# A change to a kernel

A Trainium2 kernel in raw Bass. Each change is traced through the code before it is run; then its result is given, and at the end why.

## The inputs

From the reference program:

~~~python
D_MODEL = 1024
BATCH = 1
SEQ = 256
DEPTH = 4
GRID_W = 64
CTX_LEN = 256
N_MIXERS = 3
N_CONV_LAYERS = (DEPTH + 2) // 3
N_SSM_LAYERS = (DEPTH + 1) // 3
N_ATTN_LAYERS = DEPTH // 3
DEEPNORM_ALPHA = (2 * DEPTH) ** 0.25
DEEPNORM_BETA = (8 * DEPTH) ** -0.25
LN_EPS = 1e-5
RMS_EPS = 1e-6
CONV_WIDTH = 31
SSM_D_INNER = 2 * D_MODEL
SSM_HEAD_DIM = 64
SSM_HEADS = SSM_D_INNER // SSM_HEAD_DIM
SSM_GROUPS = 8
SSM_HPG = SSM_HEADS // SSM_GROUPS
SSM_STATE = 128
SSM_CONV_WIDTH = 5
SSM_CHUNK = 128
SSM_BC = SSM_GROUPS * SSM_STATE
SSM_XBC = SSM_D_INNER + 2 * SSM_BC
SSM_IN = SSM_D_INNER + SSM_XBC + 2 * SSM_HEADS
ATTN_HEAD_DIM = 64
ATTN_HEADS = D_MODEL // ATTN_HEAD_DIM
ATTN_KV_HEADS = 4
ATTN_Q_PER_KV = ATTN_HEADS // ATTN_KV_HEADS
ATTN_QKV = (ATTN_HEADS + 2 * ATTN_KV_HEADS) * ATTN_HEAD_DIM
ATTN_BLOCK = 128
ROPE_THETA = 10000.0
FFN_HIDDEN = -(-8 * D_MODEL // (3 * 256)) * 256
F32 = jnp.float32
kernel_name = "hybrid_conv_ssd_gqa_diffusion_trunk"
~~~

The reference program's inputs, by name, type and shape:

~~~text
x: float32 [1, 256, 1024]
c: float32 [1, 1024]
ctx: float32 [1, 256, 1024]
c_ctx: float32 [1024]
ada_w: float32 [4, 1024, 6144]
ada_b: float32 [4, 6144]
ln_mix_g: float32 [4, 1024]
ln_mix_b: float32 [4, 1024]
ln_ffn_g: float32 [4, 1024]
ln_ffn_b: float32 [4, 1024]
ffn_w1: float32 [4, 1024, 2816]
ffn_w3: float32 [4, 1024, 2816]
ffn_w2: float32 [4, 2816, 1024]
conv_pw1_w: float32 [2, 1024, 2048]
conv_pw1_b: float32 [2, 2048]
conv_dw_w: float32 [2, 31, 1024]
conv_dw_b: float32 [2, 1024]
conv_norm_g: float32 [2, 1024]
conv_norm_b: float32 [2, 1024]
conv_pw2_w: float32 [2, 1024, 1024]
conv_pw2_b: float32 [2, 1024]
ssm_in_w: float32 [1, 1024, 6208]
ssm_conv_w: float32 [1, 5, 4096]
ssm_conv_b: float32 [1, 4096]
ssm_a_log: float32 [1, 64]
ssm_dt_bias: float32 [1, 64]
ssm_d: float32 [1, 32]
ssm_norm_g: float32 [1, 2048]
ssm_out_w: float32 [1, 2048, 1024]
attn_qkv_w: float32 [1, 1024, 1536]
attn_q_norm: float32 [1, 64]
attn_k_norm: float32 [1, 64]
attn_out_w: float32 [1, 1024, 1024]
~~~

## The kernel

This version passes the check below. Parts that the changes do not touch are left out, as marked.

~~~python
from contextlib import ExitStack
import numpy as np
import concourse.bass as bass
from concourse import mybir
F32 = mybir.dt.float32
F32R = mybir.dt.float32r
ALU = mybir.AluOpType
ACT = mybir.ActivationFunctionType
P = 128
D = 1024
KT = D // P
SEG = 256
N = 2 * SEG
DEPTH = 4
MIX, FFN = 0, 1
ALPHA = (2 * DEPTH) ** 0.25
# ... lines 17 to 21 left out
HT = FH // P
FG = HT // 2
# ... lines 24 to 32 left out
CONV_LAYERS, SSM_LAYER, ATTN_LAYER = (0, 3), 1, 2
# ... lines 34 to 37 left out
FFN_UNITS = 4 * FG + 2 * FG
# ... lines 39 to 42 left out
UNITS = ffn_base(DEPTH - 1) + FFN_UNITS
NORMS = [("conv", 0), (MIX, 0), (FFN, 0), (MIX, 1), (FFN, 1), (MIX, 2), (FFN, 2), ("conv", 3), (MIX, 3), (FFN, 3)]
OPERANDS = [((MIX, 0), 8), (("conv", 0), 8), ((FFN, 0), 8), ((MIX, 1), 8), (("ssm", 1), 16), ((FFN, 1), 8), ((MIX, 2), 8),
            (("attn", 2), 8), ((FFN, 2), 8), ((MIX, 3), 8), (("conv", 3), 8), ((FFN, 3), 8)]
X_BASE = {key: sum(n for _, n in OPERANDS[:i]) for i, (key, _) in enumerate(OPERANDS)}
def params():
    at, out = 0, {}
    for name, width in (
        [(f"ln_{w}_{s}{L}", KT) for L in range(DEPTH) for w in ("mix", "ffn") for s in "gb"]
        + [(f"{name}{j}", width) for j in range(2) for name, width in
           (("pw1_b", 2 * KT), ("dw", KT * (TAPS + 1)), ("cn_g", KT), ("cn_b", KT), ("pw2_b", KT))]
        + [("ada_b", DEPTH * 96), ("sconv", 32 * (CW + 1)), ("snorm", 16), ("sskip", 16), ("dt_b", 1), ("a_log", 1),
# ... lines 55 to 64 left out
def program(nc, xT, condT, par_d, cst_d, adaw, wstream, out_d, layers=DEPTH):
    root = ExitStack()
    with root:
# ... lines 68 to 72 left out
        xh = sb("xh", [P, KT, N], F32R)
# ... lines 74 to 155 left out
        x_ready = sem("x_ready")
# ... lines 157 to 171 left out
        xf_ready = sem("xf_ready")
# ... lines 173 to 227 left out
        q_ready = sem("q_ready")
        sc_done = sem("sc_done")
        mx_ready = sem("mx_ready")
        ex_ready = sem("ex_ready")
        pr_ready = sem("pr_ready")
        ptr_done = sem("ptr_done")
        pt_ready = sem("pt_ready")
        pv_done = sem("pv_done")
        STATES = ((6, 0), (6, 1), (7, 0), (3, 0), (3, 1), (7, 1))
        def unit_done(n):
            return 2 + n + 1
        def segs(L):
            return (0, 1) if L < ATTN_LAYER else (1,)
        def first(L):
            return segs(L)[0] * SEG
        def tok(L):
            return slice(first(L), N)
        WIDE = ffn_base(ATTN_LAYER)
        def ring(n):
            return 2 if n < WIDE else 4
        def split_slot(n):
            u = (n - WIDE) % 4
            if n < WIDE or u < 2:
                return wh[:, n % 2, :], wl[:, n % 2, :]
            at = HT * SEG + (u - 2) * UNIT
            return hidh[:, at:at + UNIT], hidl[:, at:at + UNIT]
        def col(name, k, width=1):
            at = PAR[name][0]
            return par[:, at + k:at + k + width]
        def modc(L, m, k, c):
            at = (m * KT + k) * 2 + c
            return mod[:, L % 2, at:at + 1]
        def half(a):
# ... lines 261 to 266 stand in the diff
        def _(sp):
            sp.dma_start(condraw[:, :, :], condT).then_inc(cond_landed, 16)
            for c in range(EARLY):
                sp.dma_start(ada_early[:, c, :, :], adaw[c, :, :, :]).then_inc(early_landed[c], 16)
                if c == 0:
                    sp.dma_start(cst[:, :], cst_d[:, 0:NCST]).then_inc(par_landed, 16)
                    sp.dma_start(par[:, :], par_d).then_inc(par_landed, 16)
            sp.dma_start(h[:, :, :], xT).then_inc(h_landed, 16)
            def load(n, slot, split=None):
                if split is not None:
                    sp.wait_ge(split_ready, split)
                sp.dma_start(raw[:, slot, :], wstream[n, :, :]).then_inc(raw_landed[slot], 16)
            for slot in range(4):
                load(slot, slot)
            whole = used - used % 4
            with sp.Fori(1, whole // 4) as i:
                for slot in range(4):
                    load(i * 4 + slot, slot, i * 4 + (slot - 3))
            for n in range(whole, used):
                load(n, n % 4, n - 3)
            for k in range(KT):
                sp.wait_ge(h_ready, k + 1)
                if layers == DEPTH:
                    sp.dma_start(out_d[:, k, :], h[:, k, SEG:N]).then_inc(out_landed, 16)
                else:
                    sp.dma_start(out_d[:, k, :], h[:, k, :]).then_inc(out_landed, 16)
            sp.wait_ge(out_landed, 16 * KT)
        @block.gpsimd
        def _(pool):
            pool.memset(credit[:, 0:1], 0.0).then_inc(split_free, 2)
            def low_part(base, g=0):
                hi, lo = split_slot(base)
                pool.wait_ge(hi_ready, g * 4 + base + 1)
                pool.tensor_tensor(lo, raw[:, base % 4, :], hi.bitcast(F32), ALU.subtract).then_inc(split_ready, 1)
            for a, b in ((0, min(WIDE, used)), (WIDE, used)):
                if b - a >= 8:
                    with pool.Fori(0, (b - a) // 4) as i:
# ... lines 304 to 309 left out
        def _(act):
# ... lines 311 to 317 left out
            def high_part(base, g=0, stride=4):
                hi, _ = split_slot(base)
                n = g * stride + base
                act.wait_ge(raw_landed[base % 4], g * (4 * stride) + 16 * (base // 4 + 1))
                back = 2 if base < WIDE + 2 else 4
                act.wait_ge(split_free, n + (3 - back))
                act.activation(hi, raw[:, base % 4, :], ACT.Copy).then_inc(hi_ready, 1)
            def high_parts(a, b):
                b = min(b, used)
                for a, b in ((a, min(b, WIDE)), (max(a, WIDE), b)):
                    if b - a >= 8:
                        with act.Fori(0, (b - a) // 4) as i:
                            for c in range(4):
                                high_part(a + c, i)
                        a += (b - a) // 4 * 4
                    for n in range(a, b):
                        high_part(n)
# ... lines 335 to 354 left out
                act.activation(rs[:, tok(L)], rs[:, tok(L)], ACT.Exp, scale=-0.5).then_inc(rstd_ready, 1)
            def post_norm(L, which, a, end):
                li = NORMS.index((which, L))
                src = lambda m: h[:, m, tok(L)]
                act.preload_act_table_set("natural_log_exp_and_others")
                early = end if end <= WIDE else end + 2
                high_parts(a, early)
                squares(which, L, src, range(4))
                high_parts(early, early + 1)
                squares(which, L, src, range(4, KT))
                inverse_deviation(which, L)
                final = which == FFN and L == layers - 1
                def next_residual(k):
                    act.wait_ge(x_ready, x0 + k + 1)
                    act.activation(h[:, k, tok(L)], h[:, k, tok(L)], ACT.Identity, scale=affine[:, 32 + k:33 + k],
                                   bias=affine[:, 40 + k:41 + k]).then_inc(ah_ready, 1)
                if final:
                    for k in range(KT):
                        act.wait_ge(u_ready, KT * li + k + 1)
                        act.activation(src(k), src(k), ACT.Identity, scale=col(f"ln_ffn_g{L}", k),
                                       bias=col(f"ln_ffn_b{L}", k)).then_inc(h_ready, 1)
                    return
                x0 = X_BASE[(FFN, L) if which == MIX else (MIX, L + 1)]
                for k in range(KT):
                    act.wait_ge(u_ready, KT * li + k + 1)
                    for c in segs(L):
                        t = slice(c * SEG, (c + 1) * SEG)
                        ins = act.activation(act_tmp[:, k % 2, t], h[:, k, t], ACT.Identity,
                                             scale=affine[:, 2 * k + c:2 * k + c + 1],
                                             bias=affine[:, 16 + 2 * k + c:17 + 2 * k + c])
                    ins.then_inc(xf_ready, 1)
                    if k >= 1:
# ... lines 387 to 398 stand in the diff
                            act.wait_ge(cpair_done[L], g + 1)
                        else:
                            act.wait_ge(split_free, unit_done(mix_base(L) + g * 4 + 3))
                        act.wait_ge(cpair_free[L], g * 2 + p + 1)
                        act.activation(act_tmp[:, p, tok(L)], bank[2 * p + 1][:, tok(L)], ACT.Sigmoid,
                                       bias=par[:, bass.ds(g * 2 + (PAR[f"pw1_b{j}"][0] + KT + p), 1)]
                                       ).then_inc(cgate_done[L], 1)
                    high_part(mix_base(L) + ring(mix_base(L)) + 3, g)
                    for p in range(2):
                        act.wait_ge(cpair_free[L], g * 2 + p + 3)
                        for i in range(PE_TAPS[L]):
                            w = par[:, bass.ds(g * (2 * (TAPS + 1)) + (p * (TAPS + 1) + PAR[f"dw{j}"][0] + i), 1)]
                            ins = act.activation(diag[:, p, i, :], cst[:, 0:P], ACT.Copy, scale=w)
                        ins.then_inc(diag_ready[L], 1)
                    if L == 0:
                        for i in range(2):
# ... lines 415 to 420 stand in the diff
                squares("conv", L, lambda m: cz[:, m * n:(m + 1) * n], range(KT))
                inverse_deviation("conv", L)
                act.preload_act_table_set("silu_and_others")
                for m in range(KT):
                    act.wait_ge(u_ready, KT * li + m + 1)
                    z = cz[:, m * n:(m + 1) * n]
                    act.activation(z, z, ACT.Silu, scale=col(f"cn_g{j}", m), bias=col(f"cn_b{j}", m)
                                   ).then_inc(silu_ready, 1)
                lead = mix_base(L) + 16 + ring(mix_base(L))
                if L == 0:
                    high_parts(lead, lead + 2)
                    act.wait_ge(mod_done, 1)
                    first_residual()
                    lead += 2
                post_norm(L, MIX, lead, ffn_base(L))
            def ffn(L):
                act.preload_act_table_set("silu_and_others")
                lead = ring(ffn_base(L))
                if L + 1 < layers:
                    c0 = CHUNKS * (L + 1)
                    if L > 0:
# ... lines 442 to 449 stand in the diff
                        load_ada(g + (c0 + 1), 1, g * 2 + (2 * c0 + 2))
                    high_part(ffn_base(L) + lead + 2, g)
                    for p in range(2):
                        if p == 0:
                            act.wait_ge(pair_done[L], g + 1)
                        else:
                            act.wait_ge(split_free, unit_done(ffn_base(L) + g * 4 + 3))
                        act.wait_ge(pair_free[L], g * 2 + p + 1)
# ... lines 458 to 463 stand in the diff
                act.wait_ge(split_free, unit_done(n))
                if role < 2:
                    act.activation(zs[:, role, :], bank[role][:, :], ACT.Silu).then_inc(proj_read, 1)
                else:
                    r = role - 2
                    act.activation(xraw[:, r, :, 2:2 + SEG], half(bank[r % 2][:, :]), ACT.Copy).then_inc(proj_read, 1)
            def ssm_silu(g, par, r):
                act.wait_ge(conv_done, g * 4 + r + 1)
                act.activation(xc[:, par, r, :], tmp[:, r % 2, :], ACT.Silu).then_inc(xc_ready, 1)
            def ssm_group(it, gg):
                g = it * 2 + gg
                last = isinstance(it, int) and gg == 1
                base = mix_base(SSM_LAYER) + 7 + 6 * gg
                def decay(n):
                    act.wait_ge(seg_ready, g * 8 + n + 1)
                    act.activation(seg[:, n % 3, :], seg[:, n % 3, :], ACT.Exp).then_inc(seg_exp, 1)
                    if n >= 2:
                        act.wait_ge(yh_done, g * 8 + n - 1)
                    act.activation(act_tmp[:, n % 2, :], bank[(2, 4, 5)[n % 3]][:, :], ACT.Exp).then_inc(e_ready, 1)
                def unit(role):
                    if last and role > 1:
                        return
                    r = role if last else (role - 2) % 6
                    ssm_project(it * 12 + (5 + 6 * gg + r), role)
                    high_part(base + r, it, 12)
                def silu(r):
                    if not last:
                        ssm_silu(g + 1, 1 - gg, r)
                unit(2)
                unit(3)
                decay(0)
# ... lines 495 to 507 stand in the diff
                decay(7)
                unit(1)
# ... lines 510 to 524 stand in the diff
                    for rows, end in ((slice(0, 32), (c + 1) * CH - 1), (slice(32, 64), c * CH)):
# ... lines 526 to 537 stand in the diff
                ssm_group(GROUPS // 2 - 1, 0)
                ssm_group(GROUPS // 2 - 1, 1)
                act.preload_act_table_set("natural_log_exp_and_others")
                act.wait_ge(yg_ready, 2 * GROUPS)
                def squares_of(g):
                    if g >= 2:
                        act.wait_ge(gsq_used, g - 1)
                    for e in range(2):
                        act.activation(gsq[:, g % 2, e, :], yall[:, (2 * g + e) * N:(2 * g + e + 1) * N], ACT.Square
                                       ).then_inc(gsq_ready, 1)
                squares_of(0)
                for g in range(GROUPS):
                    if g + 1 < GROUPS:
                        squares_of(g + 1)
                    act.wait_ge(gsq_used, g + 1)
                    if g >= 2:
                        act.wait_ge(grs_used, g - 1)
                    act.activation(grs[:, g % 2, :], bank[4 + g % 2][:, :], ACT.Ln, scale=4.0, bias=col("eps_rms", 0))
                    act.drain()
                    act.activation(grs[:, g % 2, :], grs[:, g % 2, :], ACT.Exp, scale=-0.5).then_inc(grs_ready, 1)
                    if g:
                        high_part(b + 50 + g)
                post_norm(SSM_LAYER, MIX, b + 58, b + 65)
            def attn_mixer():
                b = mix_base(ATTN_LAYER)
# ... lines 563 to 569 stand in the diff
                            act.wait_ge(qkv_done, g * 3 + t + 1)
                        else:
                            act.wait_ge(split_free, unit_done(b + g * 4 + 3))
                        dst, src = to(i, t)
                        act.activation(dst, src, ACT.Copy).then_inc(qkv_free, 1)
                    high_part(b + 5, g)
                copy_out(0, 0, lambda i, t: (kv[:, t, :], bank[t][:, :]))
                with act.Fori(0, 2) as i:
                    copy_out(i + 1, i, lambda i, t: (q[:, bass.ds(i * (4 * SEG) + t * SEG, SEG)], bank[t][:, SEG:N]))
                def head_scales(c0, src):
                    for e in range(2):
                        act.activation(act_tmp[:, e, :], src(e), ACT.Square).then_inc(hsq_ready, 1)
                    for e in range(2):
                        act.wait_ge(hms_done, c0 + e + 1)
                        act.activation(rsh[:, e, :], bank[4 + e][:, :], ACT.Ln, bias=col("eps_rms", 0))
                    act.drain()
                    for e in range(2):
                        act.activation(rsh[:, e, :], rsh[:, e, :], ACT.Exp, scale=-0.5).then_inc(hrs_ready, 1)
                    act.wait_ge(hn_ready, c0 + 2)
                head_scales(0, lambda e: kv[:, 2 + e, :])
                with act.Fori(0, 2) as i:
                    head_scales(i * 2 + 2, lambda e: q[:, bass.ds(i * (4 * SEG) + e * N, N)])
                def numerators(t, s):
                    act.wait_ge(mx_ready, t + 1)
                    act.activation(prob[:, s % 4, :], bank[s % 4][:, :], ACT.Exp, scale=0.125,
                                   bias=asm_[:, s % 4, 1:2], accum_out=asm_[:, s % 4, 2:3]).then_inc(ex_ready, 1)
                def steps(it, last):
                    for s in range(8):
                        if not (last and s == 7):
                            numerators(it * 8 + s + 1, s + 1)
                        act.wait_ge(ptr_done, it * 8 + s + 1)
                        act.activation(pT[:, s % 2, :], bank[4 + s % 2][:, :], ACT.Copy).then_inc(pt_ready, 1)
                numerators(0, 0)
                with act.Fori(0, 3) as it:
                    steps(it, False)
                steps(3, True)
                post_norm(ATTN_LAYER, MIX, b + 14, WIDE)
# ... lines 607 to 613 left out
            for L in range(layers):
                if L in CONV_LAYERS:
                    conv_mixer(L)
                elif L == SSM_LAYER:
# ... lines 618 to 622 left out
        def _(pe):
# ... lines 624 to 645 left out
            def out_product(n0, L, operand):
                for s in range(2):
                    for ku in range(4):
                        n = n0 + 4 * s + ku
                        if s == 1 and ku == 3:
                            moments(L, MIX, False)
# ... lines 652 to 655 left out
                        if s == 1 and ku == 0:
                            shift(L, MIX)
                moments(L, MIX, True)
            def shift(L, which):
                pe.wait_ge(zsum_ready, 2 * L + which + 1)
                pe.matmul(bank[0][:, tok(L)], meanm[:, 1, :], part[0][:, tok(L)], start=True, stop=True
                          ).then_inc(shift_done, 1)
            def moments(L, which, late):
                i = 2 * L + which
# ... lines 665 to 706 left out
            def conv_mixer(L):
                def project(g, before_unit=lambda ku: None):
                    def before(t):
                        if t % 2 == 0:
                            pe.wait_ge(cpair_free[L], g * 2 + t // 2 + 1)
                    for ku in range(4):
                        before_unit(ku)
                        four_tiles(g * 4 + (mix_base(L) + ku), mix_base(L) + ku, x_tiles(tok(L), ku), bank[0:4], tok(L),
                                   ku == 0, ku == 3, [None, cpair_done[L], None], before if ku == 0 else None,
                                   X_BASE[MIX, L] + 2 * ku)
# ... lines 717 to 732 left out
                project(0)
                with pe.Fori(0, 3) as g:
                    project(g + 1, lambda ku: late_modulation(g, ku))
# ... lines 736 to 745 left out
            def ffn(L):
# ... lines 747 to 749 left out
                with pe.Fori(0, FG) as g:
                    for ku in range(4):
                        four_tiles(g * 4 + (ffn_base(L) + ku), ffn_base(L) + ku, x_tiles(tok(L), ku), bank[0:4], tok(L),
                                   ku == 0, ku == 3, [None, pair_done[L], None], before if ku == 0 else None,
                                   X_BASE[FFN, L] + 2 * ku)
# ... lines 755 to 758 left out
                if L + 1 < layers:
                    ada_rows(CHUNKS * (L + 1) + FG)
                    ada_columns(CHUNKS * (L + 1) + FG)
                n0 = ffn_base(L) + 4 * FG
# ... lines 763 to 766 left out
                for s in range(2):
# ... lines 768 to 770 left out
                    def unit(ku, j, start, last):
                        four_tiles(n0 + FG * s + ku, n0 + FG * s + j, [hid(ku * 2), hid(ku * 2 + 1)], banks, tok(L),
# ... lines 773 to 775 left out
                    if s == 1:
                        shift(L, FFN)
                    with pe.Fori(0, (FG - 3) // 4) as i:
                        for j in range(1, 5):
                            unit(i * 4 + j, j, False, False)
                    for j in range(1 + (FG - 3) // 4 * 4, FG - 1):
                        unit(j, j, False, False)
                    if s == 1:
                        moments(L, FFN, False)
                    pe.wait_ge(hid_ready[L], HT)
                    unit(FG - 1, FG - 1, False, True)
                moments(L, FFN, True)
            def one_tile(q, slot, to, first=False):
                n = q + mix_base(SSM_LAYER)
                pe.wait_ge(split_ready, n + 1)
                for k in range(KT):
                    w = slice(k * P, (k + 1) * P)
                    if first:
                        pe.wait_ge(x_ready, X_BASE[MIX, SSM_LAYER] + k + 1)
# ... lines 795 to 799 left out
            def ssm_group(it, gg):
                g = it * 2 + gg
                last = isinstance(it, int) and gg == 1
# ... lines 803 to 805 left out
                def unit(role):
# ... lines 807 to 811 left out
                    one_tile(q, (mix_base(SSM_LAYER) + 5 + 6 * gg + r) % 2, bank[r % 2])
# ... lines 813 to 878 left out
            def ssm_mixer():
                t = lambda i: yall[0:64, i * N:(i + 1) * N]
                for q in range(5):
# ... lines 882 to 885 left out
                    one_tile(q, (mix_base(SSM_LAYER) + q) % 2, bank[(q + 1) % 2], q == 0)
# ... lines 887 to 894 left out
                with pe.Fori(0, GROUPS // 2 - 1) as it:
# ... lines 896 to 899 left out
                n0 = mix_base(SSM_LAYER) + 49
# ... lines 901 to 911 left out
                for s in range(2):
                    for ku in range(8):
                        if s == 0 and ku + 1 < GROUPS:
                            group_square(ku + 1)
                        if s == 1 and ku == 7:
                            moments(SSM_LAYER, MIX, False)
                        pe.wait_ge(x_ready, X_BASE["ssm", SSM_LAYER] + 2 * ku + 2)
                        n = n0 + 8 * s + ku
                        four_tiles(n, n, [x16(2 * ku), x16(2 * ku + 1)], bank[4 * s:4 * s + 4], tok(SSM_LAYER), ku == 0,
                                   ku == 7, [y_done] * 3)
                        if s == 1 and ku == 0:
                            shift(SSM_LAYER, MIX)
                moments(SSM_LAYER, MIX, True)
            def attn_mixer():
                L = ATTN_LAYER
                b = mix_base(L)
                def group(g, cols):
                    def before(t):
                        pe.wait_ge(qkv_free, g * 4 + t + 1)
                    for ku in range(4):
                        four_tiles(g * 4 + (b + ku), b + ku, x_tiles(cols, ku), bank[0:4], cols, ku == 0, ku == 3,
                                   [qkv_done] * 3, before if ku == 0 else None, X_BASE[MIX, L] + 2 * ku)
                group(0, slice(0, N))
                with pe.Fori(0, 2) as i:
                    group(i + 1, slice(SEG, N))
# ... lines 937 to 954 left out
                with pe.Fori(0, 2) as i:
# ... lines 956 to 989 left out
                with pe.Fori(0, 3) as it:
# ... lines 991 to 998 left out
            for L in range(layers):
                if L in CONV_LAYERS:
                    conv_mixer(L)
                elif L == SSM_LAYER:
# ... lines 1003 to 1007 left out
        def _(dve):
# ... lines 1009 to 1036 left out
            def fold_affine(L, which):
                nl, m = (L, 3) if which == MIX else (L + 1, 0)
                g, b = (col(f"ln_{lname(which)}_{x}{L}", 0, KT) for x in "gb")
# ... lines 1040 to 1048 left out
                if which == FFN and nl in CONV_LAYERS:
# ... lines 1050 to 1073 left out
            def post_norm(L, which, n_sweep):
                li = NORMS.index((which, L))
                src = lambda m: h[:, m, tok(L)]
                final = which == FFN and L == layers - 1
                dve.wait_ge(ah_ready, KT * (2 * L + which) + KT)
                def residual_sum(m, done=None):
                    s, t = divmod(m, 4)
                    if t < 3:
                        dve.wait_ge(y_done, 6 * (2 * L + which) + 3 * s + t + 1)
                    else:
                        dve.wait_ge(split_free, unit_done(n_sweep[s]))
                    for c in segs(L):
                        u = slice(c * SEG, (c + 1) * SEG)
                        ins = dve.scalar_tensor_tensor(h[:, m, u], bank[m][:, u], modc(L, 3 * which + 2, m, c),
# ... lines 1088 to 1092 left out
                i2 = 2 * L + which
# ... lines 1094 to 1105 left out
                if not final:
                    fold_affine(L, which)
                dve.wait_ge(shift_done, li + 1)
                for m in range(4):
                    dve.tensor_tensor(src(m), src(m), bank[0][:, tok(L)], ALU.subtract).then_inc(d_ready, 1)
                dve.scalar_tensor_tensor(p(1), bank[0][:, tok(L)], -4.0, p(0), ALU.mult, ALU.add).then_inc(dsum_ready, 1)
                square_sum(0)
                for m in range(4, KT):
                    dve.tensor_tensor(src(m), src(m), bank[0][:, tok(L)], ALU.subtract)
                square_sum(1)
                dve.drain()
                residual_sum(4, d_ready)
                residual_sum(5, d_ready)
                dve.drain()
                dve.tensor_tensor(p(0), src(4), src(5), ALU.add).then_inc(dsum_ready, 1)
                residual_sum(6, d_ready)
                square_sum(2)
                residual_sum(7, d_ready)
                dve.drain()
                dve.tensor_tensor(p(1), src(6), src(7), ALU.add).then_inc(dsum_ready, 1)
                square_sum(3)
                deviations(which, L, src)
                if not final:
                    nxt = L + (which == FFN)
                    if which == MIX:
                        dve.memset(credit[:, 2:3], 0.0).then_inc(pair_free[nxt], 2)
                    elif nxt in CONV_LAYERS:
                        dve.memset(credit[:, 2:3], 0.0).then_inc(cpair_free[nxt], 2)
                    elif nxt == ATTN_LAYER:
                        dve.memset(credit[:, 2:3], 0.0).then_inc(qkv_free, 4)
                def low(k):
                    dve.wait_ge(xf_ready, xf_before + k + 1)
                    dve.tensor_tensor(xl[:, k, tok(L)], act_tmp[:, k % 2, tok(L)], xh[:, k, tok(L)].bitcast(F32),
                                      ALU.subtract).then_inc(x_ready, 1)
# ... lines 1140 to 1158 stand in the diff
                lo = segs(L)[0]
                dve.memset(vbuf[:, :, :, 0:PAD], 0.0)
                dve.memset(vbuf[:, :, :, PAD + SEG:VW], 0.0)
                dve.memset(credit[:, 3:4], 0.0).then_inc(taps_done[L], 2)
                n = N - first(L)
                z = lambda m: cz[:, m * n:(m + 1) * n]
                def pair(g, last, counted):
                    for p in range(2):
                        m = g * 2 + p
                        dve.wait_ge(cgate_done[L], m + 1)
                        dve.wait_ge(taps_done[L], m + 1)
                        dve.scalar_tensor_tensor(
                            vbuf[:, p, lo:2, PAD:PAD + SEG], half(bank[2 * p][:, :])[:, lo:2, :],
                            par[:, bass.ds(m + PAR[f"pw1_b{j}"][0], 1)], half(act_tmp[:, p, :])[:, lo:2, :],
                            ALU.add, ALU.mult).then_inc(cpair_free[L], 1)
                        dve.tensor_copy(dwc[:, p, :],
                                        par[:, bass.ds(m * (TAPS + 1) + PAR[f"dw{j}"][0], TAPS + 1)])
                    dve.drain()
                    for tap in range(PE_TAPS[L], TAPS):
                        for p in range(2):
                            acc = half(cacc[:, p, :])[:, lo:2, :]
                            v = vbuf[:, p, lo:2, tap:tap + SEG]
                            w = dwc[:, p, tap:tap + 1]
                            if tap == PE_TAPS[L]:
                                dve.tensor_scalar(acc, v, w, dwc[:, p, TAPS:TAPS + 1], ALU.mult, ALU.add)
                            else:
                                dve.scalar_tensor_tensor(acc, v, w, acc, ALU.mult, ALU.add)
                        dve.drain()
                        if last and tap == PE_TAPS[L] + 4:
                            dve.wait_ge(shift_done, li + 1)
                            for m in range(KT - 2):
                                dve.tensor_tensor(z(m), z(m), bank[0][:, tok(L)], ALU.subtract).then_inc(d_ready, 1)
                    if last:
                        for p in range(2):
                            acc = cacc[:, p, tok(L)]
                            dve.tensor_tensor(acc, acc, bank[0][:, tok(L)], ALU.subtract)
                        dve.drain()
                    for p in range(2):
                        m = g * 2 + p
                        dve.wait_ge(taps_done[L], m + 3)
                        ins = dve.tensor_tensor(cz[:, bass.ds(m * n, n)], cacc[:, p, tok(L)], bank[4 + p][:, tok(L)],
                                                ALU.add)
                        if last:
                            ins.then_inc(d_ready, 1)
                        elif counted:
                            ins.then_inc(z_ready, 1)
                with dve.Fori(0, 2) as g:
                    pair(g, False, True)
                pair(2, False, False)
                pair(3, True, False)
# ... lines 1209 to 1227 left out
            def ffn(L):
                with dve.Fori(0, FG) as g:
# ... lines 1230 to 1243 left out
                if L + 1 < layers:
                    ada_to_sbuf(CHUNKS * (L + 1) + FG)
                    ada_to_mod(CHUNKS * (L + 1) + FG, FG, L + 1)
                    finish_mod(L + 1)
            def ssm_conv(g, r):
                if r == 0:
                    at = PAR["sconv"][0]
                    for role, first_tile, step in ((0, 16, 1), (1, 24, 1), (2, 0, 2), (3, 1, 2)):
                        src = par[:, bass.ds(g * ((CW + 1) * step) + (at + (CW + 1) * first_tile), CW + 1)]
                        dve.tensor_copy(sconv[:, role, :], src)
                    dve.drain()
                if isinstance(g, int) and g == 0:
                    dve.wait_ge(proj_read, r + 1)
                    if r >= 2:
                        dve.wait_ge(xc_ready, r - 1)
                else:
                    dve.wait_ge(proj_read, g * 6 + (r - 1))
                    dve.wait_ge(xc_ready, g * 4 + r - 1)
                acc = half(tmp[:, r % 2, :])
                for tap in range(CW):
                    v, w = xraw[:, r, :, tap:tap + SEG], sconv[:, r, tap:tap + 1]
                    if tap == 0:
                        ins = dve.tensor_scalar(acc, v, w, sconv[:, r, CW:CW + 1], ALU.mult, ALU.add)
                    else:
                        dve.drain()
                        ins = dve.scalar_tensor_tensor(acc, v, w, acc, ALU.mult, ALU.add)
                ins.then_inc(conv_done, 1)
            ORDER = ((0, 1, 2, 3), (1, 0, 3, 2))
            def ssm_group(it, gg):
                g = it * 2 + gg
                last = isinstance(it, int) and gg == 1
# ... lines 1275 to 1342 left out
                for n in range(9):
# ... lines 1344 to 1347 left out
                    if not last and n in (2, 4, 6):
                        for r in {2: (0, 1), 4: (2,), 6: (3,)}[n]:
                            ssm_conv(g + 1, r)
# ... lines 1351 to 1360 left out
            def ssm_mixer():
# ... lines 1362 to 1367 left out
                dve.wait_ge(split_free, unit_done(mix_base(SSM_LAYER)))
                dve.tensor_scalar(x, bank[1][0:64, :], col("dt_b", 0)[0:64, :], None, ALU.add).then_inc(dt_read, 1)
                dve.drain()
                dve.tensor_scalar(nx, x, -1.0, None, ALU.mult)
                dve.drain()
                dve.tensor_tensor(nx, nx, x, ALU.min).then_inc(dt_neg, 1)
                dve.wait_ge(dt_log, 1)
                dve.tensor_scalar(d1, e, 1.0, -1.0, ALU.add, ALU.add)
                dve.drain()
                dve.tensor_scalar(eq, d1, 0.0, None, ALU.is_equal)
                dve.drain()
                dve.tensor_tensor(d1, d1, eq, ALU.add)
                dve.drain()
                dve.reciprocal(d1, d1)
                dve.tensor_tensor(lg, lg, e, ALU.mult)
                dve.drain()
                dve.tensor_tensor(lg, lg, d1, ALU.mult)
                dve.tensor_tensor(eq, eq, e, ALU.mult)
                dve.drain()
                dve.tensor_tensor(lg, lg, eq, ALU.add)
                dve.drain()
                dve.scalar_tensor_tensor(dt, x, 0.0, lg, ALU.max, ALU.add)
                dve.wait_ge(a_ready, 1)
                dve.drain()
                dve.tensor_scalar(nx, dt, a[:, 0:1], -1.0, ALU.mult, ALU.mult)
                dve.drain()
                for c in range(NC):
                    cols = slice(c * CH, (c + 1) * CH)
                    dve.tensor_tensor_scan(cum[0:32, cols], ones[0:32, 0:CH], nx[0:32, cols], 0.0, ALU.mult, ALU.add)
                    ins = dve.tensor_tensor_scan(cum[32:64, cols][:, ::-1], ones[32:64, 0:CH], nx[32:64, cols][:, ::-1],
                                                 0.0, ALU.mult, ALU.add)
                dve.drain()
                dve.memset(credit[:, 2:3], 0.0).then_inc(cum_ready, 1)
                for c in range(NC):
# ... lines 1402 to 1418 stand in the diff
                ssm_group(GROUPS // 2 - 1, 0)
                ssm_group(GROUPS // 2 - 1, 1)
                for g in range(GROUPS):
                    dve.wait_ge(grs_ready, g + 1)
                    f32 = (tmp, act_tmp)[g % 2]
                    for e in range(2):
                        k = 2 * g + e
                        a, b = (xh, xl) if k < KT else (x2h, x2l)
                        args = (yall[:, k * N:(k + 1) * N], col("snorm", k), grs[:, g % 2, :], ALU.mult, ALU.mult)
                        dve.scalar_tensor_tensor(f32[:, e, :], *args)
                        dve.scalar_tensor_tensor(a[:, k % KT, :], *args)
                    dve.drain()
                    for e in range(2):
                        k = 2 * g + e
                        a, b = (xh, xl) if k < KT else (x2h, x2l)
                        dve.tensor_tensor(b[:, k % KT, :], f32[:, e, :], a[:, k % KT, :].bitcast(F32), ALU.subtract
                                          ).then_inc(x_ready, 1)
                    dve.memset(credit[:, 2:3], 0.0).then_inc(grs_used, 1)
            def attn_mixer():
                dve.wait_ge(att_landed, 16)
                dve.wait_ge(vt_done, 1)
                for b in range(2):
                    ins = dve.tensor_copy(vtok[:, 2 * b:2 * b + 2, :], bank[6 + b][:, :].rearrange("p (c f) -> p c f", c=2))
                ins.then_inc(vt_read, 1)
                cos, sin = (att[:, ATT[n] - NCST:ATT[n] - NCST + SEG].unsqueeze(1) for n in ("cos", "sin"))
                def rotary(c0, gain, src, blocks):
                    t = slice(N - blocks * SEG, N)
                    wide = lambda a: a.rearrange("p (b t) -> p b t", b=blocks)
                    c, s_ = (a.broadcast_to([P, blocks, SEG]) for a in (cos, sin))
                    for e in range(2):
                        dve.wait_ge(hrs_ready, c0 + e + 1)
                        x = src(e, 0)
# ... lines 1451 to 1461 left out
                with dve.Fori(0, 2) as i:
# ... lines 1463 to 1503 left out
                with dve.Fori(0, 3) as it:
# ... lines 1505 to 1511 left out
            with dve.Fori(0, EARLY) as c:
# ... lines 1513 to 1519 left out
            for L in range(layers):
# ... lines 1521 to 1523 left out
                elif L == SSM_LAYER:
# ... lines 1525 to 1529 left out
                post_norm(L, MIX, sweeps)
                ffn(L)
                n0 = ffn_base(L) + 4 * FG
                post_norm(L, FFN, [n0 + FG - 1, n0 + 2 * FG - 1])
# ... lines 1534 to 1541 left out
def weight_units(i, layers=DEPTH):
# ... lines 1543 to 1555 left out
    for L in range(layers):
        if L in CONV_LAYERS:
# ... lines 1558 to 1561 left out
        if L == SSM_LAYER:
# ... lines 1563 to 1569 left out
        if L == ATTN_LAYER:
# ... lines 1571 to 1579 left out
        groups(w1, w3, 0, FG)
        sweeps(tiles(i["ffn_w2"][L]), FG)
# ... lines 1582 to 1586 left out
def small_parameters(i):
# ... lines 1588 to 1594 left out
    for L in range(DEPTH):
# ... lines 1596 to 1605 left out
    put("ada_b", np.repeat(np.asarray(i["ada_b"]).reshape(DEPTH * 48, P).T, 2, axis=1))
# ... lines 1607 to 1636 left out
def laid_out(i, layers=DEPTH):
# ... lines 1638 to 1658 left out
~~~

## The check

Each version is built for the chip and then run in the instruction-level simulator with its race detector on. The run must end, and the outputs must be finite and agree with the reference within bounds. A version can fail by a data race, a semaphore race, a deadlock, NaN or inf, wrong values, a read of memory that it has not written, or a refusal by the build. The simulator fills memory that was never written with NaN and refuses most reads of bytes that still belong to an earlier tile.

## Change 1, to the kernel above

~~~diff
--- before.py
+++ after.py
@@ -261,6 +261,7 @@
             return a.rearrange("p (s t) -> p s t", s=2)
         def lname(which):
             return ("mix", "ffn")[which]
+        LEAD_IN = {(which, L): 0 if which == FFN and L + 1 == SSM_LAYER else 2 for which in (MIX, FFN) for L in range(DEPTH)}
         used = sum(mix_base(1) if L == 0 else MIXER_UNITS[L] + FFN_UNITS for L in range(layers))
         block = root.enter_context(nc.Block())
         @block.sync
@@ -387,12 +388,14 @@
                         next_residual(k - 1)
                     if k == 2:
                         high_parts(early + 1, end + ring(end))
+                    if k in (5, 7) and LEAD_IN[which, L]:
+                        high_part(end + ring(end) + (k == 7))
                 next_residual(KT - 1)
             def conv_mixer(L):
                 j = CONV_LAYERS.index(L)
                 act.preload_act_table_set("sigmoid_and_others")
-                with act.Fori(0, 4) as g:
-                    for c in range(3):
+                def pair(g, skip=0):
+                    for c in range(skip, 3):
                         high_part(mix_base(L) + ring(mix_base(L)) + c, g)
                     for p in range(2):
                         if p == 0:
@@ -415,6 +418,9 @@
                             ada_row_out(g * 2 + (EARLY + i), 6)
                             load_ada(g * 2 + (EARLY + i + 1), 0, g * 4 + (2 * (EARLY + i) + 1))
                             load_ada(g * 2 + (EARLY + i + 1), 1, g * 4 + (2 * (EARLY + i) + 2))
+                pair(0, LEAD_IN[FFN, L - 1] if L else 0)
+                with act.Fori(1, 4) as g:
+                    pair(g)
                 n = N - first(L)
                 li = NORMS.index(("conv", L))
                 act.preload_act_table_set("natural_log_exp_and_others")
@@ -442,8 +448,8 @@
                         act.wait_ge(x_ready, X_BASE[FFN, L] + 1)
                         load_ada(c0, 0, None)
                         load_ada(c0, 1, None)
-                with act.Fori(0, FG) as g:
-                    for c in range(2):
+                def group(g, skip=0):
+                    for c in range(skip, 2):
                         high_part(ffn_base(L) + lead + c, g)
                     if L + 1 < layers:
                         load_ada(g + (c0 + 1), 0, g * 2 + (2 * c0 + 1))
@@ -458,6 +464,9 @@
                         act.activation(act_tmp[:, p, tok(L)], bank[2 * p][:, tok(L)], ACT.Silu
                                        ).then_inc(gate_done[L], 1)
                     high_part(ffn_base(L) + lead + 3, g)
+                group(0, LEAD_IN[MIX, L])
+                with act.Fori(1, FG) as g:
+                    group(g)
                 post_norm(L, FFN, ffn_base(L) + 4 * FG + lead, ffn_base(L) + FFN_UNITS)
             def ssm_project(q, role):
                 n = mix_base(SSM_LAYER) + q
@@ -495,13 +504,13 @@
                 decay(1)
                 unit(4)
                 silu(0)
+                silu(1)
                 decay(2)
-                silu(1)
                 decay(3)
                 unit(5)
                 decay(4)
+                decay(5)
                 silu(2)
-                decay(5)
                 unit(0)
                 silu(3)
                 decay(6)
@@ -510,15 +519,17 @@
             def ssm_mixer():
                 b = mix_base(SSM_LAYER)
                 t = lambda i: yall[0:64, i * N:(i + 1) * N]
+                high_part(b + 2)
                 act.wait_ge(dt_neg, 1)
                 act.activation(t(2), t(1), ACT.Exp)
                 act.drain()
                 act.activation(t(3), t(2), ACT.Ln, bias=col("one", 0)[0:64, :]).then_inc(dt_log, 1)
                 act.activation(t(9)[:, 0:1], col("a_log", 0)[0:64, :], ACT.Exp).then_inc(a_ready, 1)
-                high_part(b + 2)
-                for q in range(1, 5):
+                def project(q):
                     ssm_project(q, q + 1)
                     high_part(b + q + 2)
+                project(1)
+                project(2)
                 act.wait_ge(cum_ready, 1)
                 for c in range(NC):
                     cols = slice(c * CH, (c + 1) * CH)
@@ -526,12 +537,16 @@
                         ins = act.activation(t(7)[rows, cols], cum[rows, cols], ACT.Exp, scale=-1.0,
                                              bias=cum[rows, end:end + 1])
                 ins.then_inc(w_ready, 1)
+                project(3)
+                ssm_silu(0, 0, 0)
+                project(4)
+                ssm_silu(0, 0, 1)
+                ssm_silu(0, 0, 2)
+                ssm_silu(0, 0, 3)
+                act.preload_act_table_set("natural_log_exp_and_others")
                 act.wait_ge(tot_ready, 1)
                 act.activation(tokq[:, 3, :, :], bank[3][:, 256:512].rearrange("p (c h) -> p c h", c=NC), ACT.Exp
                                ).then_inc(tot_ready, 1)
-                for r in range(4):
-                    ssm_silu(0, 0, r)
-                act.preload_act_table_set("natural_log_exp_and_others")
                 with act.Fori(0, GROUPS // 2 - 1) as it:
                     ssm_group(it, 0)
                     ssm_group(it, 1)
@@ -563,7 +578,7 @@
                 act.preload_act_table_set("natural_log_exp_and_others")
                 act.dma_start(att[:, :], cst_d[:, NCST:NCST + NATT]).then_inc(att_landed, 16)
                 def copy_out(g, i, to):
-                    for c in range(3):
+                    for c in range(LEAD_IN[FFN, ATTN_LAYER - 1] if isinstance(g, int) else 0, 3):
                         high_part(b + 2 + c, g)
                     for t in range(4):
                         if t < 3:
@@ -1140,19 +1155,16 @@
                 xf_before = KT * (2 * L + which)
                 for k in range(KT):
                     normalise(which, L, k, src)
-                    dve.drain()
                     if not final:
+                        dve.drain()
                         for c in segs(L):
                             t = slice(c * SEG, (c + 1) * SEG)
                             dve.tensor_scalar(xh[:, k, t], h[:, k, t], affine[:, 2 * k + c:2 * k + c + 1],
                                               affine[:, 16 + 2 * k + c:17 + 2 * k + c], ALU.mult, ALU.add)
                     if k + 2 < KT:
                         centre(src(k + 2), L)
-                    if k and not final:
-                        low(k - 1)
-                if not final:
-                    dve.drain()
-                    low(KT - 1)
+                    if not final:
+                        low(k)
             def conv_mixer(L):
                 j = CONV_LAYERS.index(L)
                 li = NORMS.index(("conv", L))
@@ -1402,17 +1414,19 @@
                     for rows, end in ((slice(0, 32), (c + 1) * CH - 1), (slice(32, 64), c * CH)):
                         dve.tensor_scalar(diag[rows, c * 64:(c + 1) * 64], cst[rows, 0:64], cum[rows, end:end + 1],
                                           None, ALU.mult)
+                ssm_conv(0, 0)
                 dve.wait_ge(w_ready, 1)
                 dve.tensor_tensor(w, w, dt, ALU.mult)
                 dve.drain()
                 dve.memset(credit[:, 2:3], 0.0).then_inc(rows_ready, 1)
+                ssm_conv(0, 1)
+                ssm_conv(0, 2)
                 dve.wait_ge(toks_done, 1)
                 dve.tensor_copy(tokq[:, 0:2, :, :], bank[2][:, :].rearrange("p (q c h) -> p q c h", q=2, c=NC))
                 dve.tensor_copy(tokq[:, 2, :, :], bank[3][:, 0:256].rearrange("p (c h) -> p c h", c=NC)
                                 ).then_inc(tot_ready, 1)
+                ssm_conv(0, 3)
                 dve.wait_ge(tot_ready, 2)
-                for r in range(4):
-                    ssm_conv(0, r)
                 with dve.Fori(0, GROUPS // 2 - 1) as it:
                     ssm_group(it, 0)
                     ssm_group(it, 1)
~~~

### Trace

1. Hunks, in the diff's order.
- `LEAD_IN`: a Python table, 0 for (FFN, L=0), else 2.
- ACT `post_norm`: two extra `high_part` calls at k = 5 and 7 (`wh`/`wl` ring, `raw`, `hi_ready`, `split_free`).
- ACT `conv_mixer`: trip 0 peeled with `skip`.
- ACT `ffn`: trip 0 peeled the same way.
- ACT `ssm_group`: `silu(1)` ahead of `decay(2)`, `decay(5)` ahead of `silu(2)`.
- ACT `ssm_mixer`: `high_part(b + 2)` moved up; projections split around the `cum_ready` block; silus moved ahead of the `tot_ready` wait.
- ACT attention `copy_out`: skips units already converted.
- DVE `post_norm` tail: drain now only when not final; `low(k)` replaces `low(k - 1)`; closing drain and `low(KT - 1)` removed (`xh`, `xl`, `act_tmp`, `x_ready`).
- DVE `ssm_mixer`: the four `ssm_conv(0, r)` spread among other work.

2. Do the unit numbers stay consecutive? `post_norm` issues up to `end + ring(end) - 1`, then `end + ring(end)` and `end + ring(end) + 1`. FFN `group(0, 2)` then has an empty range(2, 2) and continues at `lead + 2`, which is `ring + 2`. Conv `pair(0, 2)` issues only c = 2, at `ring + 2`. Attention has mix base b below WIDE, so its ring is 2; `copy_out(0, ...)` starts at b + 4, after b + 2 and b + 3 were issued early. For (FFN, 0) the table gives 0 and the SSM mixer issues b + 2 itself. Each unit is issued exactly once, in order.

3. Can the early `high_part` hang ACT? It waits `split_free >= n + (3 - back)`. For n = end + ring, back equals the ring, so the need is end + 3 = `unit_done(end)` + 0, since `unit_done(end)` = end + 3. So unit `end`, the first unit of the next phase, must finish. That unit needs `x_ready` for k = 0 and 1. ACT has issued `xf_ready` for k = 0 to 5 by then, and DVE gives the bank credit before its normalising loop. At k = 7, n = end + ring + 1 needs unit end + 1, hence `x_ready` for k = 2 and 3, covered by `xf_ready` for 2 and 3. DVE's progress needs `xf_ready` of the same k, which ACT increments before these calls. The PE lines 747 to 749 are left out; the printed lines show no cycle.

4. Does the SSM reorder hang? ACT runs project(1), project(2), waits `cum_ready`, raises `w_ready`. DVE raises `cum_ready`, writes `diag`, then `ssm_conv(0, 0)` needs `proj_read >= 1`, satisfied by project(1). Then it waits `w_ready`, which ACT raises without needing conv 0. Conv 1 needs `proj_read >= 2`. Conv 2 needs `proj_read >= 3` and `xc_ready >= 1`: ACT does project(3) then silu 0, which needs `conv_done >= 1`. Conv 3 needs `proj_read >= 4` and `xc_ready >= 2`: ACT does project(4) and silu 1. Silu 3 needs conv 3, which follows DVE's first `tot_ready` increment, so ACT's later wait for `tot_ready >= 1` is met. DVE then waits for 2. No cycle there. `diag` and `w` are still followed by a drain before the `rows_ready` memset.

5. The group order: `silu(1)` needs `conv_done` 2 of group g + 1, produced at DVE n = 2 along with r = 0. DVE's conv r = 1 needs `xc_ready >= (g+1)*4`, already met by the previous group. `decay(5)` before `silu(2)`: DVE's conv 2 at n = 4 needs `xc_ready` from `silu(0)`, and conv 3 at n = 6 needs the one from `silu(1)`; both come earlier. Lines 1344 to 1347 are left out, but nothing printed makes a cycle.

6. Now the DVE tail. For a non-final norm, trip k issues `normalise`, `dve.drain()`, then
`dve.tensor_scalar(xh[:, k, t], h[:, k, t], ...)` for each c, then `centre(src(k + 2), L)` if k + 2 < 8, then `low(k)`:
`dve.wait_ge(xf_ready, xf_before + k + 1)` and
`dve.tensor_tensor(xl[:, k, tok(L)], act_tmp[:, k % 2, tok(L)], xh[:, k, tok(L)].bitcast(F32), ALU.subtract)`.
So `low(k)` reads the very `xh` slice that the same trip wrote. Before the change, `low(k - 1)` ran after trip k's drain, which stood between the write of `xh[:, k - 1]` and its read; `low(KT - 1)` had its own drain.

7. Question: does anything now order the write of `xh[:, k]` before the read?
- Trip 0: write `xh[:, 0]`, `centre(src(2))`, wait, read `xh[:, 0]`. `centre`'s body is left out.
- Trip 3: the same with `centre(src(5))`.
- Trips 6 and 7: 8 < 8 and 9 < 8 are false, so `centre` is not called. The sequence is `tensor_scalar` into `xh[:, 6]`, wait, `tensor_tensor` reading `xh[:, 6]`. No drain stands between them, and trip 7 has none after it either, as the closing drain is gone.

8. Could the `xf_ready` wait supply the order? ACT raises `xf_ready` after its own affine activation from `h` into `act_tmp`, gated by `u_ready`. The count `u_ready` reaches KT*li + k + 1 for the normalised `h[:, k]`, which precedes the drain. Neither the `xh` `tensor_scalar` nor anything after it in the trip before `low(k)` carries a `then_inc` in the printed lines, so the `xf_ready` count that `low(k)` waits for does not follow its completion. The wait covers `act_tmp`, not `xh`.

9. Could issue order on the engine supply it? The Trainium skill's VectorE page says that the pipeline flush between operations does not make a same-engine read-after-write safe, and that the tail of a just-written tile was read stale without a semaphore. A wait on an unrelated semaphore is only a sequencer instruction. The kernel follows the same rule elsewhere: after `scalar_tensor_tensor(dt, ...)` it has `dve.wait_ge(a_ready, 1)` and still a `dve.drain()` before reading `dt`; the SSM high/low split drains between writing `a` and reading it. So the pair in trips 6 and 7 is two unordered accesses to `xh`.

10. The final branch: skipping the drain after `normalise` leaves only `centre` of other tiles, with ACT's read gated by `u_ready`. No fault shows there.

11. Weighing. The unit counts and new wait orders close on the printed lines. The unordered `xh` write and read at k = 6 and 7 occurs in every non-final norm, on every schedule, first in layer 0's mixer norm. The forecast is that the race detector reports a same-engine read-after-write on `xh` before any value comparison.

Verdict before the run: it fails with a data race (chance of passing: 4 in 100).

### Result

The version failed with a data race.

~~~text
RaceCondition: Single-core race (core 0)
READ(xh) without proper synchronization with prior op WRITE(xh) which is DVE instruction #351, but this READ is only synchronized with DVE instructions through #350.
Prior Instruction I-10005 : DVE TensorScalarPtr out=[dt.float32r@xh_set:[[4096, 128], [1, 256]]] in=[dt.float32@h_set:[[4096, 128], [1, 256]], dt.float32@affine_set:[[56, 128], [1, 1]], dt.float32@affine_set+16:[[56, 128], [1, 1]]] op0=AluOpType.mult reverse0=False op1=AluOpType.add reverse1=False apply_transpose=False is_tensor_scalar_addr=False is_scalar_tensor_tensor=False is_tensor_tensor_scan=False negate_second_output=False 
Current Instruction I-10009 : DVE TensorTensor wait:S[xf_ready]>=1 out=[dt.float32r@xl_set:[[4096, 128], [1, 512]]] in=[dt.float32@act_tmp_set:[[1024, 128], [1, 512]], dt.float32@xh_set:[[4096, 128], [1, 512]]] op=AluOpType.subtract  update:S[x_ready]++1
~~~

## Trying a fix

Steps 6 to 9 hold: write #351 is `xh[:, 0]`, and `low(0)`, waiting `xf_ready` 1, is ordered only through #350. `centre` gives no order either. One drain after it serves every trip, and likely the final norm's `centre`-to-`normalise` pair, which step 10 missed.

~~~diff
--- before.py
+++ after.py
@@ -1164,4 +1164,5 @@
                     if k + 2 < KT:
                         centre(src(k + 2), L)
+                    dve.drain()
                     if not final:
                         low(k)
~~~

Every `low(k)` now follows a drain that follows its `xh` writes, and `centre(src(k + 2), L)` is drained before trip k + 2 normalises it, in the final norm too. No count changes, and the drain waits on no other engine, so it adds no cycle. The remaining risk is a second fault, hidden so far, in the early `high_part` calls or the reordered SSM work, whose partners are partly left out. Passing is the likelier outcome. Chance of passing: 80 in 100.

The patched version passed the check.

The run confirms that the drain before `low(k)` closes the reported race and that nothing else in the patched version fails the check; the patched version was not run on a chip. It cures the fault. It gives up the final norm's drain-free trips: one drain each is back, and in that norm nothing printed needs it at k = 6 and 7, where neither `centre` nor `low` is called. The `centre`-to-`normalise` pair there is a guess at left-out lines, and no run tested it alone.

## Why change 1 failed

The rule, from the message: a DVE read of bytes that DVE wrote needs completion ordering, not issue order. In the original kernel the next trip's drain, or the closing one, stood between the `xh` write and `low(k - 1)`.

On a chip the harm is unclear. The Trainium skill's VectorE page measured stale tails for back-to-back operations but says one intervening DVE operation removes them. At k = 0 the c = 1 write intervenes. At k = 6 and 7 no `centre` call follows, so the last write is adjacent to the read, but the `xf_ready` wait may delay it (not run).

The trace in hindsight. The forecast was right, and steps 6 to 9 decided it. Step 7 left trip 0 open because `centre` is left out; the result settles it, since the race is already reported at k = 0, before the k = 6 and 7 pairs that step 11 relied on. Step 9 omitted the page's exception for one intervening operation. Step 8's link between `u_ready` and `normalise` rests on left-out lines. Steps 3 to 5 found no hang; the patched version keeps those hunks, so the simulator confirms them there. Step 10 is incomplete: `centre(src(k + 2), L)` and trip k + 2's `normalise` are handed the same tile of `h`, and in the final norm the change leaves no printed drain between them. Both bodies are left out, and the failing run stopped at layer 0's mixer norm, so whether that was a second race is open; the patched version has a drain there.

To carry over. When a one-trip lag between a producer and a reader on the same engine is removed, check that a drain, or a wait for a semaphore raised by that producer or by something ordered after its completion, still stands between them; a wait on the reader's other input does not cover it unless its semaphore is so raised.
